# A change to a kernel

A Trainium2 kernel in Tile. Each change is traced through the code before it is run; then its result is given, and at the end why.

## The inputs

From the reference program:

~~~python
D_MODEL = 1024
BATCH = 1
SEQ = 1024
DEPTH = 1
CHUNK = 64
N_ATTN_HEADS = 8
HEAD_DIM = 64
ATTN_WIDTH = N_ATTN_HEADS * HEAD_DIM
CONV_GROUPS = 8
CONV_WIDTH_CH = 512
CONV_K = 3
Q_BLOCK = 128
FFN_HIDDEN = int(math.ceil(8 * D_MODEL / 3 / 256) * 256)
RMS_EPS = 1e-6
_COLS = [ATTN_WIDTH, ATTN_WIDTH, ATTN_WIDTH, N_ATTN_HEADS,
         CONV_WIDTH_CH, CONV_WIDTH_CH, CONV_WIDTH_CH,
         D_MODEL, D_MODEL]
IN_COLS = sum(_COLS)
_SPLITS = list(np.cumsum(_COLS)[:-1])
kernel_name = "hybrid_shortconv_fox_sandwich_block"
_drawn_inputs = setup_inputs
def setup_inputs(seed: int = 0) -> dict:
    key = jax.random.key(seed)
    ks = jax.random.split(key, 12)
    f32 = jnp.float32
    def nrm(k, shape, fan_in):
        return jax.random.normal(k, shape, f32) * (fan_in ** -0.5)
    def gain(k):
        return 1.0 + 0.05 * jax.random.normal(k, (DEPTH, D_MODEL), f32)
    return {
        "x": jax.random.normal(ks[0], (BATCH, SEQ, D_MODEL), f32),
        "norm_mix_pre": gain(ks[1]),
        "norm_mix_post": gain(ks[2]),
        "w_in": nrm(ks[3], (DEPTH, D_MODEL, IN_COLS), D_MODEL),
        "b_f": 2.0 + 0.5 * jax.random.normal(ks[4], (DEPTH, N_ATTN_HEADS), f32),
        "conv_w": nrm(ks[5], (DEPTH, CONV_K, CONV_WIDTH_CH), CONV_K),
        "w_branch": nrm(ks[6], (DEPTH, 2, ATTN_WIDTH, D_MODEL), ATTN_WIDTH),
        "w_out": nrm(ks[7], (DEPTH, D_MODEL, D_MODEL), D_MODEL),
        "norm_ffn_pre": gain(ks[8]),
        "norm_ffn_post": gain(ks[9]),
        "w_gate_up": nrm(ks[10], (DEPTH, D_MODEL, 2 * FFN_HIDDEN), D_MODEL),
        "w_down": nrm(ks[11], (DEPTH, FFN_HIDDEN, D_MODEL), FFN_HIDDEN),
    }
def setup_inputs(seed=0):
    import zlib
    import numpy as np
    out = dict(_drawn_inputs(seed))
    spreads = {}
    factors = {}
    for name, (base, spread) in spreads.items():
        noise = np.random.default_rng([zlib.crc32(name.encode()), seed]).standard_normal(out[name].shape)
        drawn = base * np.exp(spread * noise) if base else spread * noise
        out[name] = __import__('jax').numpy.asarray(drawn.astype(out[name].dtype))
    for name, factor in factors.items():
        out[name] = (out[name] * factor).astype(out[name].dtype)
    return out
~~~

## The kernel

This version passes the check below. Parts that the changes do not touch are left out, as marked.

~~~python
from collections import defaultdict, deque
from contextlib import ExitStack
from types import SimpleNamespace
import concourse.bass as bass
import concourse.tile as tile
from concourse import mybir
from concourse.masks import make_identity, make_upper_triangular
from concourse._compat import with_exitstack
F32 = mybir.dt.float32
F32R = mybir.dt.float32r
AF = mybir.ActivationFunctionType
ALU = mybir.AluOpType
PSUM = bass.MemoryType.PSUM
DRAM = bass.MemoryType.DRAM
P = 128
S = 1024
D = 1024
KT = D // P
ST = S // P
NC = 512
H = 8
HD = 64
AW = 512
FH = 2816
NF = FH // P
NK = NF // 2
NG = (NK + 1) // 2
EPS = 1e-6
BIG = 1e30
C_Q, C_K, C_V = 0, 512, 1024
C_GB, C_GC, C_HC = 1544, 2056, 2568
C_GATE_C, C_GATE_A = 3080, 4104
VF = AW + H
TAIL = 4
NPRE = 10
# ... lines 36 to 53 left out
):
    n1, n2 = slice(0, NC), slice(NC, S)
    engines = ("tensor", "vector", "scalar", "gpsimd", "sync")
    strict = [()]
    class InOrder:
        def __init__(self, name):
            self.name, self.engine = name, getattr(bass_nc, name)
        def __getattr__(self, name):
            def call(*args, **kw):
                ins = getattr(self.engine, name)(*args, **kw)
                if self.name in strict[0] and ins is not None:
                    tc.keep_in_program_order(ins)
                return ins
            return call
# ... lines 68 to 77 left out
    def pool(name, bufs=1, side="left", space=None):
        kw = dict(name=name, bufs=bufs)
        if space is not DRAM:
            kw["reuse_waits"] = "tile"
        if space is not None:
            kw["space"] = space
        else:
            kw["side"] = side
        stack = ExitStack()
        ctx.callback(stack.close)
        return stack.enter_context(tc.tile_pool(**kw)), stack.close
    def f32(ap):
        return ap.bitcast(F32)
    def add(o, a, b):
        nc.vector.tensor_tensor(o, a, b, op=ALU.add)
    def sub(o, a, b):
        nc.vector.tensor_tensor(o, a, b, op=ALU.subtract)
    def mul(o, a, b):
        nc.vector.tensor_tensor(o, a, b, op=ALU.mult)
    def copy(o, a):
        nc.scalar.activation(o, a, AF.Copy)
    def split(hi, lo, src):
        copy(hi, src)
        sub(lo, src, f32(hi))
    def mm3(ps, a, b, start, stop, **kw):
        ah, al = a
        bh, bl = b
        nc.tensor.matmul(ps, ah, bh, start=start, stop=False, **kw)
        nc.tensor.matmul(ps, ah, bl, start=False, stop=False, **kw)
        nc.tensor.matmul(ps, al, bh, start=False, stop=stop, **kw)
    cpool, _ = pool("const")
    stat, _ = pool("stat", 4, side="right")
    dpool, _ = pool("dram", space=DRAM)
    c_dram = dpool.tile([H, S], F32, name="c_dram")
    v_dram = dpool.tile([S, AW], F32, name="v_dram")
    x2_dram = dpool.tile([S, D], F32, name="x2_dram")
    qk_dram = [dpool.tile([2, P, S], F32, name=f"qk_dram{j}") for j in range(4)]
    ya_dram = [dpool.tile([P, S], F32, name=f"ya_dram{m}") for m in range(4)]
    a_dram = {
        o: [dpool.tile([2, P, NC], F32, name=f"a_dram{o}{g}") for g in range(NG)]
        for o in ("A11", "A12", "A22", "S1", "S2", "S3", "S4")
    }
    pre_dram = [dpool.tile([2, P, NC], F32, name=f"pre_dram{f}") for f in range(NPRE)]
    ri_dram = [dpool.tile([2, S], F32, name=f"ri_dram{j}") for j in range(4)]
    wt_dram = [dpool.tile([2, 4, P, 2, NC], F32, name=f"wt_dram{n}") for n in range(2)]
    w22_dram = dpool.tile([2, 4, P, NC], F32, name="w22_dram")
    sg_dram = [dpool.tile([2, P, S], F32, name=f"sg_dram{d}") for d in range(8)]
    ident = cpool.tile([P, P], F32, name="ident")
    make_identity(bass_nc, ident)
    tri = cpool.tile([P, P], F32, name="tri")
    make_upper_triangular(bass_nc, tri)
    ones = cpool.tile([P, P], F32, name="ones")
    nc.vector.memset(ones, 1.0)
    mask = cpool.tile([P, P], F32, name="mask")
    cw = cpool.tile([P, 3, 4], F32, name="cw")
    bf = cpool.tile([P, H], F32, name="bf")
    ff = cpool.tile([P, ST, H], F32, name="ff")
    def pad(p, columns, name):
        p.tile([P, columns], F32, name=name, bufs=1)
    gcol = cpool.tile([P, KT], F32, name="gcol")
    pad(stat, 24, "pad_s")
    def bcast_row(row, p, **kw):
        g = p.tile([P, row.shape[-1]], F32, **kw)
        nc.sync.dma_start(g, row.partition_broadcast(P))
        return g
    def st_tile(name, w=1):
        return stat.tile([P, w], F32, tag=name, name=name)
    def rms_scale(ssq, rest=None, tile_=st_tile, w=1, between=None):
        va, sq, r0 = (tile_(n, w) for n in ("va", "sq", "r0"))
        eps = EPS if rest is None else rest
        nc.vector.tensor_scalar(va, ssq, 1.0 / D, eps, op0=ALU.mult, op1=ALU.add)
        if rest is None:
            nc.scalar.activation(sq, va, AF.Sqrt)
        else:
            nc.scalar.activation(sq, ssq, AF.Sqrt, scale=1.0 / D, bias=rest)
        if between:
            between()
# ... lines 155 to 158 left out
        else:
            mul(t0, r0, va)
            mul(t0, t0, r0)
        nc.vector.tensor_scalar(t0, t0, -0.5, 1.5, op0=ALU.mult, op1=ALU.add)
        mul(r1, r0, t0)
        return r1
    zp, z_close = pool("z", side="right")
    def z_tile(name, dt=F32, w=S):
        return zp.tile([P, S], dt, tag="z", name=name, bufs=2)[:, :w]
    h_pool, h_close = pool("h1", side="right")
    def h_pair(name, shape):
        return [h_pool.tile(shape, F32R, name=f"{name}{t}") for t in "hl"]
# ... lines 171 to 179 left out
    def load_x(st):
        xt = ax.tile([P, D], F32, tag="x", name="xt", bufs=3)
        rows = x2d[st * P : (st + 1) * P, :]
        for c in (n1, n2) if st == 0 else (slice(0, D),):
            nc.sync.dma_start(xt[:, c], rows[:, c])
        return xt
    wrs = []
    def b12_tile():
        return ap.tile([P, NC + P], F32, tag="b12", name="b12", bufs=2)
    def load_wv():
        k = len(wrs)
        if k < 4:
            wr = ax.tile([P, VF], F32, tag="wr", name="wr", bufs=4)
        else:
            wr = b12_tile()[:, :VF] if k < 6 else z_tile("wr", w=VF)
        nc.sync.dma_start(wr, win[k * P : (k + 1) * P, C_V : C_V + VF])
        wrs.append(wr)
    strict[0] = engines
    gm = ax.tile([P, D], F32, name="gm")
    g8 = gm[:KT, :P]
    xq = deque([load_x(0)])
    nc.sync.dma_start(g8, norm_mix_pre[0].rearrange("(k p) -> k p", p=P))
    for _ in range(2):
        load_wv()
    xq.append(load_x(1))
    for _ in range(6):
# ... lines 206 to 208 left out
    wvh = av.tile([P, KT, VF], F32R, name="wvh")
    wvl = av.tile([P, KT, VF], F32R, name="wvl")
    def vs_tile():
        return av.tile([P, VF], F32, tag="vs", name="vs", bufs=2)
    for _ in range(2):
        vs_tile()
    spin = psa.tile([P, 2, NC], F32, tag="pv", name="spin", bufs=2)
    zero = ap.tile([P, 4, P], F32R, tag="b12h", name="zero", bufs=2)
# ... lines 217 to 219 left out
    def spins(n):
        for _ in range(n):
            nc.tensor.matmul(
                spin[:, 0, :], zero[:, 0, :], zero.rearrange("p a b -> p (a b)"),
                start=True, stop=True,
            )
    spins(7)
    gps = psa.tile([P, 4, P], F32, tag="mm", name="gps")[:, 0, :KT]
# ... lines 228 to 231 left out
    def wv_high(k):
        copy(wvh[:, k, :], wrs[k])
    def wv_low(k):
        sub(wvl[:, k, :], wrs[k], f32(wvh[:, k, :]))
    def norm_sum(st):
        xt = xq.popleft()
        hn = ap.tile([P, D], F32, tag="hn", name="hn", bufs=2)
        ssq = st_tile("ssq")
        nc.scalar.activation(hn, xt, AF.Square, accum_out=ssq)
        return xt, hn, ssq
    def norm_rest(st, xt, hn, rs):
        nc.vector.scalar_tensor_tensor(hn, xt, rs, gm, op0=ALU.mult, op1=ALU.mult)
        if st + 3 < ST:
            xq.append(load_x(st + 3))
        return hn
    def norm(st):
        xt, hn, ssq = norm_sum(st)
        return norm_rest(st, xt, hn, rms_scale(ssq))
    hraw = None
    def turn(st, hn):
# ... lines 252 to 255 left out
        for q in range(2):
            tp = psa.tile([P, 4, P], F32, tag="mm", name="tp")
# ... lines 258 to 261 left out
        if st < 4:
            if hraw is None:
                hraw = av.tile([P, KT, NC], F32, name="hraw")
            ops = []
            for q, hb_ in enumerate((hB11, hB21)):
# ... lines 267 to 280 left out
                ops.append((hh, hl))
            def rest():
                for q in range(2):
                    if st > 1:
                        copy(hraw[:, 4 * q : 4 * q + 4, ss], tps[q])
                    else:
                        for k in range(4 * q, 4 * q + 4):
                            nc.scalar.activation(
                                hraw[:, k, ss], tps[q][:, k % 4, :], AF.Identity,
                                scale=gcol[:, k : k + 1],
                            )
            return ops, rest
        b12 = b12_tile()[:, :NC].rearrange("p (a b) -> p a b", b=P)
        b12h = ap.tile([P, 4, P], F32R, tag="b12h", name="b12h", bufs=2)
        b12l = ap.tile([P, 4, P], F32R, tag="b12l", name="b12l", bufs=2)
# ... lines 296 to 298 left out
        copy(b12, tps[0])
        def rest():
            t12, t34 = (
                z_tile(n).rearrange("p (t k s) -> p t k s", t=2, k=4) for n in ("t12", "t34")
            )
            sub(t12[:, 0], b12, hraw[:, 0:4, ss])
            sub(t12[:, 1], tps[1], t12[:, 0])
            sub(t34[:, 0], tps[1], b12)
            sub(t34[:, 1], hraw[:, 4:8, ss], t12[:, 1])
            split(*(t[:, :, :, ss] for t in hT12), t12)
            split(*(t[:, :, :, ss] for t in hT34), t34)
        return [(b12h, b12l), bot], rest
    hv = VF // 2
    def v_parts(ops, at):
        pv = psa.tile([P, 2, NC], F32, tag="pv", name="pv", bufs=2)
        def part(k, a, w):
            for n in range(2):
                nc.tensor.matmul(
                    pv[:, n, :hv], ops[k // 4][a][:, k % 4, :],
                    w[:, k, n * hv : (n + 1) * hv],
                    start=k == 0 and w is wvh and a == 0, stop=k == KT - 1 and w is wvl,
                )
# ... lines 321 to 329 left out
    def v_tile(st, ops):
        pv = psa.tile([P, 2, NC], F32, tag="pv", name="pv", bufs=2)
# ... lines 332 to 344 left out
    def v_out(st, pv):
        vs = vs_tile()
        copy(vs.rearrange("p (n c) -> p n c", n=2), pv[:, :, :hv])
        nc.gpsimd.dma_start(v_dram[st * P : (st + 1) * P, :], vs[:, :AW])
        flast.append((st, vs))
        if st:
            for t, x in flast:
                add(ff[:, t, :], x[:, AW:VF], bf)
            flast.clear()
    xt = xq.popleft()
    hn = ap.tile([P, D], F32, tag="hn", name="hn", bufs=2)
# ... lines 356 to 381 left out
    for st in range(ST):
        ops, rest = cur
        if st == 0:
            def second():
                nonlocal cur
                cur = turn(1, hn1)
            pv0 = v_parts(ops, {4: second})
            strict[0] = ("vector", "scalar", "gpsimd")
            sum2 = norm_sum(2)
            rest()
            hn = norm_rest(2, *sum2[:2], rms_scale(sum2[2]))
            v_out(0, pv0)
            nc.gpsimd.dma_start(bf, b_f[0].partition_broadcast(P))
            strict[0] = ()
            continue
        if st + 1 < ST:
# ... lines 398 to 400 left out
        if st + 3 == ST:
            ax_close()
            w0, w0_close = pool("w0", side="right")
            def w0_tile(tag, dt=F32R):
                return w0.tile([P, KT, P], dt, tag=tag, name=tag, bufs=1)
# ... lines 406 to 408 left out
        v_tile(st, ops)
        rest()
    av_close()
    ap_close()
    psa_close()
    wpool, _ = pool("w")
    def flat(t):
        return t.rearrange("p a b -> p (a b)")
    def kblk(t):
        return t.rearrange("p (a b) -> p a b", b=P)
    def wtile(tag, bufs, dt=F32, shape=(P, KT, P)):
        return wpool.tile(list(shape), dt, tag=tag, name=tag, bufs=bufs)
    def raw_t():
        return wtile("raw", 3)
    def hi_t():
        return wtile("hi", 4, F32R)
    def lo_t():
        return wtile("lo", 3, F32R)
    def s4_t():
        return wtile("s4", 1, F32, (P, 4, P))
    def s4h_t():
        return wtile("s4h", 2, F32R, (P, 4, P))
    def s4l_t():
        return wtile("s4l", 2, F32R, (P, 4, P))
    def kmaj(src):
        return src.rearrange("(k p) m -> p k m", p=P)
    LO, UP = slice(0, 4), slice(4, 8)
    def prep_first(src1, there=None):
        if there is None:
            r1 = raw_t()
            nc.sync.dma_start(r1, kmaj(src1))
            h1, l1 = hi_t(), lo_t()
            split(h1, l1, r1)
        else:
            r1, h1, l1 = there
        return dict(A11=(h1[:, LO], l1[:, LO]), A12=(h1[:, UP], l1[:, UP])), r1
# ... lines 445 to 494 left out
    def prep_pair(src1, src2):
        w, r1 = prep_first(src1)
        return {**w, **prep_rest(src2, r1)}
    def prep_rest_alone(src1, src2):
        r1 = raw_t()
        nc.sync.dma_start(r1, kmaj(src1))
        return prep_rest(src2, r1)
    def bank(psp, name):
        return psp.tile([P, NC], F32, tag="mm", name=name)
    def prod(ps, w, b, first):
        (ah, al), (bh, bl) = w, b
        kw = {} if first else dict(skip_group_check=True)
        for k in range(4):
            mm3(
                ps,
                (ah[:, k, :], al[:, k, :]),
                (bh[:, k, :], bl[:, k, :]),
                first and k == 0,
                k == 3,
                **kw,
            )
    def t_(tmp, name):
        return tmp.tile([P, NC], F32, tag=name, name=name)
    def strassen_first(w, hb, psp, tmp):
        b1 = bank(psp, "b1")
        prod(b1, w["A11"], hb[B11], True)
        p1 = t_(tmp, "c21")
        copy(p1, b1)
        prod(b1, w["A12"], hb[B21], False)
        return b1, p1
    def strassen(w, hb, psp, tmp, p1=None, steps=None):
        def add_(*args):
            if steps is None:
                return add(*args)
            strict[0] = ("vector",)
            add(*args)
            strict[0] = ()
            next(steps)
        b1 = None
        if p1 is None:
            b1 = bank(psp, "b1")
            prod(b1, w["A11"], hb[B11], True)
            p1 = t_(tmp, "c21")
            copy(p1, b1)
        b2, b3 = bank(psp, "b2"), bank(psp, "b3")
        prod(b2, w["S2"], hb[T2], True)
        c12 = t_(tmp, "c12")
        add_(c12, p1, b2)
        prod(b3, w["S1"], hb[T1], True)
        c22 = t_(tmp, "c22")
        add(c22, p1, b3)
        if b1 is not None:
            prod(b1, w["A12"], hb[B21], False)
        prod(b2, w["S3"], hb[T3], False)
        add(c22, c22, b2)
        prod(b3, w["S4"], hb[B22], False)
        add(c12, c12, b3)
        prod(b2, w["A22"], hb[T4], False)
        c21 = p1
        add_(c21, p1, b2)
        return b1, c12, c21, c22
    def wo_steps(k):
# ... lines 557 to 564 left out
        copy(h[:, 0], b[:, 1])
        strict[0] = ("vector",)
        sub(a[:, 0], a[:, 1], a[:, 0])
        sub(a[:, 1], b[:, 1], a[:, 1])
# ... lines 569 to 572 left out
        sub(b[:, 0], b[:, 0], b[:, 1])
        strict[0] = ()
        for n, t in enumerate(both):
            yield
            h = flat(w0_tile("h0")).rearrange("p (a b) -> p a b", a=2)
            copy(h, t)
            strict[0] = ("vector",)
            sub(t.bitcast(F32R), t, f32(h))
            strict[0] = ()
            nc.gpsimd.dma_start(wt_dram[n][0, k], f32(h))
            nc.gpsimd.dma_start(wt_dram[n][1, k], t)
        yield
    class Pairs:
        def __init__(self, srcs, prep=None):
            self.srcs = deque(srcs)
            self.q = deque()
            self.prep = prep or prep_pair
        def get(self):
            while self.srcs and len(self.q) < 2:
                self.q.append(self.prep(*self.srcs.popleft()))
            return self.q.popleft()
    t0_, t0_close = pool("att0")
    cs_ = t0_.tile([P, H, ST], F32, name="cs_")
    for _ in range(2):
        t0_.tile([P, 2 * ST], F32, tag="rsum", name="rsum", bufs=2)
    rows4 = t0_.tile([P, 4, S], F32, tag="rows4", name="rows4", bufs=1)
    pp, pp_close = pool("p", 2)
    pst, pst_close = pool("pst", space=PSUM)
    psm, psm_close = pool("psm", 6, space=PSUM)
    def wcols(c0):
        return win[:, c0 : c0 + P]
# ... lines 604 to 610 left out
    def forget_sums():
        tmp = s4_t().rearrange("p a b -> p (a b)").rearrange("p (n s h) -> n p s h", n=8, s=ST)
        names = ["na", "ea", "u1", "ln", "d1", "ru", "logf", "pre"]
        def ft(name):
            return tmp[names.index(name)]
# ... lines 616 to 627 left out
        nc.vector.reciprocal(ru, u1)
        mul(d1, d1, ru)
        add(ln, ln, d1)
        logf = ft("logf")
# ... lines 632 to 637 left out
    def forget_store(logf, pre):
        cps = bank(psm, "cps")[:, : ST * H].rearrange("p (s h) -> p s h", s=ST)
        nc.tensor.matmul(cps, tri, logf, start=True, stop=False)
        nc.tensor.matmul(cps, ones, pre, start=False, stop=True)
        nc.vector.tensor_copy(cs_, cps.rearrange("p s h -> p h s"))
        ctp = bank(psm, "ctp")[:, :P]
        nc.tensor.transpose(ctp[: H * ST, :], cs_.rearrange("p h s -> p (h s)"), ident)
        cT = t_(pp, "so")[: H * ST, :P]
        nc.vector.tensor_copy(cT, ctp[: H * ST, :])
        nc.gpsimd.dma_start(c_dram.rearrange("h (s p) -> (h s) p", p=P), cT)
    def cb_of(j, e, again=False):
        key = j, e, again
        if key not in cbs:
            if j % 2 and not again:
                cbs[key] = t1.tile([P, S], F32, tag="cb", name="cb", bufs=2)
            else:
                cbs[key] = rows4[:, e]
            nc.sync.dma_start(cbs[key], c_dram[2 * j + e].partition_broadcast(P))
        return cbs[key]
    cbs, qks, stacks, vs_, rsums = {}, {}, {}, {}, {}
    def k_load(j):
        kl = flat(lo_t()) if j % 2 else z_tile("kl", F32R)
        nc.sync.dma_start(f32(kl), qk_dram[j][1])
        qks[j] = [None, kl]
    def q_load(j):
        qks[j][0] = flat(raw_t()) if j else z_tile("q0")
        nc.sync.dma_start(qks[j][0], qk_dram[j][0])
    def qk_tiles(j):
        stacks[j] = flat(hi_t()), flat(lo_t()), flat(hi_t()), qks[j][1]
    def split_q(j, c):
        qq, (qh, ql, _, _) = qks[j][0], stacks[j]
        nc.scalar.activation(qh[:, c], qq[:, c], AF.Copy, scale=-0.125)
        return lambda: nc.vector.scalar_tensor_tensor(
            ql[:, c], qq[:, c], -0.125, f32(qh[:, c]), op0=ALU.mult, op1=ALU.subtract
        )
    def split_k(j, c):
        _, _, kh, kl = stacks[j]
        copy(kh[:, c], f32(kl[:, c]))
        if c.stop == S:
            return lambda: sub(kl, f32(kl), f32(kh))
    def load_v(j):
        if j:
            t = t1.tile([P, ST, P], F32, tag="v", name="v", bufs=2)
        else:
            t = z_tile("v0").rearrange("p (s c) -> p s c", c=P)
        nc.sync.dma_start(
            t, v_dram[:, j * P : (j + 1) * P].rearrange("(s p) c -> p s c", p=P)
        )
        vs_[j] = t
    def qk(j, i):
# ... lines 688 to 690 left out
        sps = [pss.tile([P, 2, NC], F32, tag="S", name="sp", bufs=2) for _ in range(1 + wide)]
# ... lines 692 to 703 left out
    def groups(t):
        rows_ = steps[t][1]
        if len(rows_) == 1:
            return [[(rows_[0], 0)], [(rows_[0], 1)]]
        return [[(i, 0), (i, 1)] for i in rows_]
    def row_of(j, i, e):
        return cb_of(j, e, j == 3 and i > 3)
    def mask_of(t, i):
        j = steps[t][0]
        for e in range(2):
            c = row_of(j, i, e)[:, i * P : (i + 1) * P]
            nc.gpsimd.tensor_tensor(c, c, mask, op=ALU.add)
    def p_tile(t, e):
        if (t, e) not in ps_:
            if t == 1:
                ps_[t, e] = flat(wtile("sx", 1) if e else raw_t())
            else:
                ps_[t, e] = (
                    t1.tile([P, S], F32, tag="p", name="pt", bufs=2) if t % 2 else rows4[:, 2 + e]
                )
        return ps_[t, e]
    def p_cols(t, i, e):
        o = sum(x + 1 for x in steps[t][1] if x > i) * P
        return p_tile(t, e)[:, o : o + (i + 1) * P]
# ... lines 728 to 745 left out
    def expo(t, i, e):
        c = e * ST + i
        pt = p_cols(t, i, e)
        nc.scalar.activation(
            pt, pt, AF.Exp, bias=nms.pop((t, i, e)), scale=-1.0,
            accum_out=rsums[steps[t][0]][:, c : c + 1],
        )
    def turn_bank(t, e, half, engine):
# ... lines 754 to 757 left out
        if (t, e) not in ptTs:
            ptTs[t, e] = (
                t1.tile([P, ST, P], F32, tag="pT", name="ptT", bufs=4)
# ... lines 761 to 763 left out
        tps = pss.tile([P, 4, P], F32, tag="T", name="tps", bufs=2)
# ... lines 765 to 769 left out
        def drain():
            if engine == "ACT":
                copy(o, a)
            else:
                nc.vector.tensor_copy(o, a)
# ... lines 775 to 777 left out
    NU = len(steps)
    sps, nms, ps_, ptTs = {}, {}, {}, {}
    def step_qk(t):
        j, rows_ = steps[t]
        if j not in rsums:
            rsums[j] = t0_.tile([P, 2 * ST], F32, tag="rsum", name="rsum", bufs=2)
        for i in rows_:
            sps[t, i] = qk(j, i)
    def last_pair(w):
        mb, ma = (pst.tile([P, NC], F32, tag=t, name=t) for t in ("mb", "ma"))
        def pr(ps, a, b, first):
            prod(ps, w[a], h1b[b], first)
        c21, c12, c22, c11 = (t_(pp, n) for n in ("c21", "c12", "c22", "so"))
# ... lines 791 to 836 left out
    for ij, (kind, j, _, _) in enumerate(jobs):
# ... lines 838 to 841 left out
        if ij < 2:
            if ij == 0:
                strict[0] = ("vector", "scalar", "sync")
                heads = [
                    prep_first(wcols(a), t) for (_, _, a, _), t in zip(jobs, ((r0, h0, l0), None))
# ... lines 847 to 850 left out
                for n, (w, _) in enumerate(heads):
                    b1, b2 = bank(psm, "b1"), bank(psm, "b2")
                    p1, c11 = t_(pp, "c21"), t_(pp, "so")
                    prod(b1, w["A11"], h1b[B11], True)
# ... lines 855 to 865 left out
                nc.sync.dma_start(cw, conv_w[0].rearrange("t (c p) -> p t c", p=P))
                strict[0] = ()
            (w, r1), (c11, p1, _) = heads[ij], firsts[ij]
            w = {**w, **(prep_rest(wcols(jobs[ij][3]), r1) if ij else rest0)}
            if ij == 1:
                pairs.q.append(pairs.prep(*pairs.srcs.popleft()))
            _, c12, c21, c22 = strassen(w, h1b, psm, pp, p1)
        elif ij < len(jobs) - 1:
            if ij == 12:
# ... lines 875 to 878 left out
            if ij in (8, 10, 12, 14):
                wo_it = wo_steps((ij - 8) // 2)
            c11, c12, c21, c22 = strassen(
                pairs.get(), h1b, psm, pp, steps=wo_it if 8 <= ij < 16 else None
            )
        else:
            w = pairs.get()
            psm_close()
            strict[0] = engines
            pss, pss_close = pool("pss", space=PSUM)
            c11, c12, c21, c22 = last_pair(w)
        if kind == "qk":
            so = c11
            if ij > 1:
                so = pp.tile([P, NC], F32, tag="so", name="so")
# ... lines 894 to 896 left out
        elif kind == "z":
            zt = z_tile("zt")
            mul(zt[:, n1], c21, c11)
            mul(zt[:, n2], c12, c22)
            zts[j] = zt
        elif kind == "gb":
            for m, parts in ((j, (c11, c12)), (j + 1, (c21, c22))):
                zt = zts.pop(m)
                for n in range(2):
                    o = n * NC
                    ot = pp.tile([P, NC], F32, tag="so", name="ot")
# ... lines 908 to 910 left out
                    for t in (1, 0):
# ... lines 912 to 916 left out
                        )
                    mul(ot, ot, parts[n])
                    nc.gpsimd.dma_start(ya_dram[m][:, o : o + NC], ot)
        else:
            so = c11
            strict[0] = ()
            if ij < len(jobs) - 1:
                so = pp.tile([P, NC], F32, tag="so", name="so")
# ... lines 925 to 933 left out
    um = um_pool.tile([P, KT, S], F32, name="um")
    yq, yq_close = pool("yq", side="right")
    yb_pool, yb_close = pool("yb", side="right")
    yb = yb_pool.tile([P, 4, S], F32, name="yb")
    tp_, tp_close = pool("att3")
    def halves_of(n, name="y"):
        return [
            yq.tile([P, 4, NC], F32R, tag=f"y{t}{n}", name=f"{name}{t}{n}", bufs=1) for t in "hl"
        ]
    ya2 = [halves_of(n) for n in range(2)]
    def sg_tile():
        return tp_.tile([P, NC], F32, tag="sg", name="sg", bufs=4)
    t1, t1_close = pool("att1")
    for _ in range(2):
        t1.tile([P, S], F32, tag="p", name="pt", bufs=2)
    strict[0] = engines
    yas = {}
    def load_ya(n, m):
        yr = (wtile("sx", 1) if (n, m) == (1, 0) else raw_t()).rearrange(
            "p (m a) b -> p m (a b)", m=2
        )
        for x in range(2):
            nc.sync.dma_start(yr[:, x], ya_dram[m + x][:, (n1, n2)[n]])
            yas[n, m + x] = yr[:, x]
    def halve(hi, lo, src):
        copy(hi, src)
        return lambda: sub(lo, src, f32(hi))
    def split_ya(n, m):
        yh, yl = ya2[n]
        return halve(yh[:, m, :], yl[:, m, :], yas.pop((n, m)))
    was, sgs = {}, {}
    def load_wa(d):
        was[d] = s4_t()
        nc.sync.dma_start(
            was[d], w_branch[0, 0][:, d * P : (d + 1) * P].rearrange("(k p) m -> p k m", p=P)
        )
    def load_sg(d):
        for n, ns in enumerate((n1, n2)):
            sgs[d, n] = sg_tile()
            nc.sync.dma_start(sgs[d, n], sg_dram[d][0][:, ns])
    def split_wa(d):
        wh, wl = s4h_t(), s4l_t()
        r, was[d] = was[d], (wh, wl)
        return halve(wh, wl, r)
    def branch_a(d, n, psp, tag):
        ns = (n1, n2)[n]
        ps = psp.tile([P, NC], F32, tag=tag, name="pba")
        wh, wl = was[d]
        for k in range(4):
            mm3(
                ps, (wh[:, k, :], wl[:, k, :]), (ya2[n][0][:, k, :], ya2[n][1][:, k, :]),
                k == 0, k == 3,
            )
            yield None if k < 3 else lambda: mul(um[:, d, ns], sgs[d, n], ps)
    FILL = [(d, n) for n in range(2) for d in range(2)]
    FILL += [(d, n) for d in range(2, 6) for n in range(2)] + [(6, 0)]
    def filler():
        for d, n in FILL:
            yield from branch_a(d, n, pst, "mb")
    invs, rbs = {}, {}
    def inverse(j):
        invs[j] = st_tile("ri", 2 * ST)
        nc.vector.reciprocal(invs[j], rsums[j])
    def inverse_rows(j, psp, tag, bufs=1):
        tr = psp.tile([P, 4, P], F32, tag=tag, name="tr", bufs=bufs)[: 2 * ST, 0, :]
        nc.tensor.transpose(tr, invs[j], ident)
        def drain():
            rT = t1.tile([2 * ST, P], F32, tag="rT", name="rT", bufs=2)
            nc.vector.tensor_copy(rT, tr)
            for e in range(2):
                nc.sync.dma_start(
                    ri_dram[j][e].rearrange("(i p) -> i p", p=P), rT[e * ST : (e + 1) * ST, :]
                )
            rb = rbs[j] = tp_.tile([P, S], F32, tag="rb", name="rb", bufs=1)
            for e in range(2):
                nc.sync.dma_start(
                    rb[e * HD : (e + 1) * HD, :], ri_dram[j][e].partition_broadcast(HD)
                )
        return drain
    po = [None]
    def pv_pair(t):
        j, rows_ = steps[t]
        k0 = 0
        for i in rows_:
            if i % 4 == 3:
                po[0] = pst.tile([P, 4, P], F32, tag="ma", name="po")
# ... lines 1020 to 1034 left out
    def divide(j, n):
        ns = (n1, n2)[n]
        mul(yb[:, j, ns], yb[:, j, ns], rbs[j][:, ns])
    fill = filler()
    units = {7: 2, 8: 2, 9: 4, 10: 4, 11: 4}
# ... lines 1040 to 1043 left out
    def load_kv(j):
        cb_of(j, 0)
        cb_of(j, 1)
        k_load(j)
        load_v(j)
    def load_wb(k):
        wbr[k] = flat(wtile("sx", 1) if k == 3 else raw_t())
        nc.sync.dma_start(wbr[k], w_branch[0, 1][k * P : (k + 1) * P, :])
    def split_wb(k):
        wbh.append(flat(hi_t()))
        wbl.append(z_tile("wbl", F32R) if k == 1 else flat(lo_t()))
        return halve(wbh[k], wbl[k], wbr[k])
    def do(f, *args):
        return lambda: f(*args)
    cuts, at = defaultdict(list), defaultdict(list)
# ... lines 1059 to 1092 left out
    for t in range(2, NU + 2):
# ... lines 1094 to 1121 left out
        lows = [f for f in (g() for g in cuts.pop(t, ())) if f]
        muls = [m for m in (next(fill, None) for _ in range(units.get(t, 0))) if m]
        if t == NU:
            while muls:
# ... lines 1126 to 1151 left out
    held, held_close = pool("held", 2, space=PSUM)
    bank(held, "held")
    psm, psm_close = pool("psm2", 6, space=PSUM)
    t1_close()
    def yb_split(n, ks):
        ns = (n1, n2)[n]
        for k in ks:
            split(yb2[n][0][:, k, :], yb2[n][1][:, k, :], yb[:, k, ns])
    for m in branch_a(KT - 1, 0, psm, "mm"):
        pass
    for n in range(2):
        nc.scalar.activation(sgs[KT - 1, n], sgs[KT - 1, n], AF.Sigmoid)
    m()
    yb2 = [halves_of(0)]
    for m in branch_a(KT - 2, 1, psm, "mm"):
        pass
    yb_split(0, (0, 1))
    m()
    for m in branch_a(KT - 1, 1, psm, "mm"):
        pass
    divide(3, 0)
# ... lines 1173 to 1176 left out
    yb_split(1, range(4))
    strict[0] = ()
    yb_close()
    wo_pool, wo_close = pool("wo", side="right")
    def wide_op(p, name, n=1):
        shape = [P, 4, NC] if n == 1 else [P, n, 4, NC]
        return [p.tile(shape, F32R, tag=f"{name}{t}", name=f"{name}{t}", bufs=1) for t in "hl"]
    def load_sum(op, n, x):
        for t, o in enumerate(op):
            nc.gpsimd.dma_start(f32(o), wt_dram[n][t, :, :, x, :].rearrange("k p c -> p k c"))
    w22 = t0_.tile([P, 2, 4, NC], F32R, tag="rows4", name="w22", bufs=1)
# ... lines 1188 to 1193 left out
    def load_wo(row, c):
        wr = raw_t().rearrange("p a b -> p (a b)").rearrange("p (a b) -> p a b", a=2)
        nc.sync.dma_start(
            wr, wout_d[row * P : (row + 2) * P, c].rearrange("(k p) c -> p k c", p=P)
        )
        return wr
    def um_of(p):
        s0, s1 = (slice((2 * p + t) * P, (2 * p + t + 1) * P) for t in range(2))
        return um[:, :, s0], um[:, :, s1]
    def halves(hi, lo, src):
        copy(hi, src)
        return lambda: sub(lo, src, f32(hi))
    def um_first(p, tiles):
        h1, l1 = tiles()
        return (
            dict(A11=(h1[:, LO], l1[:, LO]), A12=(h1[:, UP], l1[:, UP])),
            halves(h1, l1, um_of(p)[0]),
        )
    def um_sums(p):
        a1, a2 = um_of(p)
        sx = wtile("sx", 1)
        sub(sx[:, UP], a1[:, LO], a2[:, LO])
        add(a2[:, LO], a2[:, LO], a2[:, UP])
        sub(sx[:, LO], a2[:, LO], a1[:, LO])
        return sx
    def um_x(sx, tiles):
        hx, lx = tiles()
        return dict(S2=(hx[:, LO], lx[:, LO]), S3=(hx[:, UP], lx[:, UP])), halves(hx, lx, sx)
    def um_2(p):
        h2, l2 = hi_t(), lo_t()
        return (
            dict(S1=(h2[:, LO], l2[:, LO]), A22=(h2[:, UP], l2[:, UP])),
            halves(h2, l2, um_of(p)[1]),
        )
    def um_4(p, sx):
        s4 = s4_t()
        sub(s4, um_of(p)[0][:, UP], sx[:, LO])
        h4, l4 = s4h_t(), s4l_t()
        return dict(S4=(h4, l4)), halves(h4, l4, s4)
    def from_raw():
        return tuple(raw_t().bitcast(F32R) for _ in range(2))
    ops0 = {}
    def um_ops0():
        w, low = um_first(0, from_raw)
        low()
        ops0.update(w)
        sx = um_sums(0)
        w, low = um_x(sx, lambda: (raw_t().bitcast(F32R), lo_t()))
        ops0.update(w)
        w, low2 = um_2(0)
        ops0.update(w)
        w, low4 = um_4(0, sx)
        ops0.update(w)
        return low, low2, low4
    for n in range(2):
        ns = slice(n * NC, (n + 1) * NC)
        for d in range(KT):
            ds_ = slice(d * P, (d + 1) * P)
            sg = sg_tile()
            nc.sync.dma_start(sg, sg_dram[d][1, :, ns])
            if d == KT - 1:
                strict[0] = ("scalar",)
                nc.scalar.activation(sg, sg, AF.Sigmoid)
                strict[0] = ()
            ps = psm.tile([P, NC], F32, tag="mm", name="pbb")
            for k in range(4):
# ... lines 1260 to 1263 left out
                )
            mul(sg, sg, ps)
            add(um[:, d, ns], um[:, d, ns], sg)
            if n == 0 and d < 4:
                op, half = (w11, w21)[d // 2], slice(d % 2 * 2, d % 2 * 2 + 2)
# ... lines 1269 to 1277 left out
    held_close()
    psm, psm_close = pool("psm3", 8, space=PSUM)
    tp_close()
    fp, fp_close = pool("f", 2)
    w4 = halves_of(1, "w")
    for t, (o, q) in enumerate(zip(w4, (nc.sync, nc.gpsimd))):
# ... lines 1284 to 1286 left out
    def es_tile(name, w=2):
        return es.tile([P, w], F32, tag=f"{name}{w}", name=name, bufs=2)
    nc.sync.dma_start(gcol, norm_ffn_pre[0].rearrange("(k p) -> p k", p=P))
    strict[0] = engines
    nc.scalar.activation(warm, ones[:, 0:1], AF.Sqrt)
    for low in lows:
        low()
    class Rows:
        def __init__(self, p):
            self.p = p
            self.s2 = es_tile("s2", 4)
            self.c, self.hn = {}, {}
        def square(self, t, n, c):
            nc.scalar.activation(
                um_of(self.p)[0][:, LO], kblk(c), AF.Square,
                accum_out=self.s2[:, 2 * n + t : 2 * n + t + 1],
            )
            self.c[t, n] = c
        def scale(self, between=None):
            ssq = es_tile("ssq")
            add(ssq, self.s2[:, 0:2], self.s2[:, 2:4])
            self.rs = rms_scale(ssq, None, es_tile, 2, between)
        def load_g(self):
            self.gpo = flat(raw_t() if self.p < 3 else wtile("sx", 1))
            nc.sync.dma_start(self.gpo, norm_mix_post[0].partition_broadcast(P))
            if self.p < 3:
                self.x1 = flat(raw_t())
                nc.sync.dma_start(self.x1, x2d[self.rows(1), :])
        def rows(self, t):
            return slice((2 * self.p + t) * P, (2 * self.p + t + 1) * P)
        def residual(self):
            self.x2 = [z_tile("x2") for _ in range(2)]
            for t in range(2):
                for n, ns in enumerate((n1, n2)):
                    nc.vector.scalar_tensor_tensor(
                        self.x2[t][:, ns], self.c[t, n], self.rs[:, t : t + 1],
                        self.gpo[:, ns], op0=ALU.mult, op1=ALU.mult,
                    )
                    if t == 0 or self.p == 3:
                        nc.gpsimd.dma_start(
                            self.x2[t][:, ns], x2d[self.rows(t), ns], accum_op=ALU.add
                        )
                if t == 1 and self.p < 3:
                    add(self.x2[t], self.x2[t], self.x1)
        def squares(self, *ts):
            if not self.hn:
                self.ssq = es_tile("ssq")
            for t in ts:
                nc.gpsimd.dma_start(x2_dram[self.rows(t), :], self.x2[t])
                self.hn[t] = flat(raw_t())
                nc.scalar.activation(
                    self.hn[t], self.x2[t], AF.Square, accum_out=self.ssq[:, t : t + 1]
                )
        def normed(self, between=None):
            rs = self.rs = rms_scale(self.ssq, None, es_tile, 2, between)
            return lambda: [
                nc.scalar.activation(self.hn[t], self.x2[t], AF.Copy, scale=rs[:, t : t + 1])
                for t in range(2)
            ]
        def turn(self):
            both = slice(2 * self.p * P, (2 * self.p + 2) * P)
            for q in range(4):
                tp = psm.tile([P, 2, 2 * P], F32, tag="mm", name="tp")
# ... lines 1350 to 1360 left out
    def f_src(f):
        return wgu[:, f * P : (f + 1) * P], wgu[:, FH + f * P : FH + (f + 1) * P]
    fw = {}
    def f_load(f):
        if f in (5, 6):
            fw[f] = [(s4h_t if f == 5 else s4l_t)() for _ in range(2)]
            for n, t in enumerate(fw[f]):
                nc.sync.dma_start(f32(t), kmaj(f_src(f)[0][n * NC : (n + 1) * NC]))
            return
        fw[f] = raw_t()
        nc.sync.dma_start(fw[f], kmaj(f_src(f)[0]))
    def f_split(f):
        f_halves(f)()
    def f_halves(f):
        r = fw[f]
        h, l = hi_t(), lo_t()
        if f in (5, 6):
            lows = [halves(h[:, c], l[:, c], f32(x)) for c, x in zip((LO, UP), r)]
            low = lambda: [x() for x in lows]
        else:
            low = halves(h, l, r)
        fw[f] = dict(A11=(h[:, LO], l[:, LO]), A12=(h[:, UP], l[:, UP]))
        return low
    def f_a(f):
        b1 = bank(psm, "b1")
        prod(b1, fw[f]["A11"], hb[B11], True)
        p1 = t_(fp, "c21")
        copy(p1, b1)
        nc.gpsimd.dma_start(pre_dram[f][0], p1)
        fw[f]["b1"] = b1
    def f_b(f):
        w = fw.pop(f)
        prod(w["b1"], w["A12"], hb[B21], False)
        c11 = t_(fp, "c12")
        copy(c11, w["b1"])
        nc.gpsimd.dma_start(pre_dram[f][1], c11)
    def both_hi_lo():
        return hi_t(), lo_t()
    hb = []
    def hb_split(n):
        op = wide_op(wo_pool, ("w11", "w21")[n])
        hb.append(op)
        lows = [
            halves(*(t[:, k : k + 2] for t in op), um[:, 4 * n + k : 4 * n + k + 2, n1])
            for k in (0, 2)
        ]
        def low():
            for x in lows:
                x()
        return low
    w = ops0
    prev = None
    for p in range(4):
        more = p < 3
        new = {}
        b2, b3, b1 = (bank(psm, n) for n in ("b2", "b3", "b1"))
        p1, c12, c22 = (t_(fp, n) for n in ("c21", "c12", "c22"))
        prod(b1, w["A11"], wob[B11], True)
        copy(p1, b1)
# ... lines 1420 to 1484 left out
    h3, h4 = halves_of(0, "h"), halves_of(1, "h")
    hb += [h22, *([t[:, b] for t in h12] for b in range(2)), h3, h4]
    def h2_sums(sl):
        a = slice(sl * P, (sl + 1) * P)
# ... lines 1489 to 1496 left out
        for op, x in ((h3, (b22, b12)), (h4, (b21, u[:, 1]))):
            w = t_(fp, "c22").rearrange("p (k s) -> p k s", k=4)
            sub(w, *x)
            srcs.append((*(t[:, :, a] for t in op), w))
        srcs.append((*(t[:, :, a] for t in h22), b22))
        yield
        lows = [halves(*x) for x in srcs]
        yield
        for low in lows:
            low()
        yield
    for f in (2, 3, 5, 6):
        f_load(f)
    f_a(0)
    prev.residual()
    f_split(2)
    f_a(1)
    low_f = f_halves(3)
    sums = h2_sums(0)
    next(sums)
    next(sums)
    low_f()
    next(sums)
    f_b(0)
    next(sums)
    f_load(4)
    f_a(2)
    prev.squares(0, 1)
    f_b(1)
    sums = h2_sums(1)
    next(sums)
    scaled = prev.normed(lambda: next(sums))
    low_f = f_halves(4)
    f_a(3)
    scaled()
    low_f()
    next(sums)
    f_b(2)
    next(sums)
    low_f = f_halves(5)
    f_b(3)
    prev.turn()
    low_f()
    f_load(7)
    f_a(4)
    f_split(6)
    sums = h2_sums(2)
    next(sums)
    next(sums)
    f_a(5)
    next(sums)
    next(sums)
    f_b(4)
    f_load(8)
    f_split(7)
    f_a(6)
    sums = h2_sums(3)
    next(sums)
    next(sums)
    f_b(5)
    f_load(9)
    f_split(8)
    next(sums)
    next(sums)
    f_a(7)
    nc.scalar.activation(warm, prev.rs[:, 1:2], AF.Silu)
    f_b(6)
    f_split(9)
    f_a(8)
    f_b(7)
    f_a(9)
    f_b(8)
    f_b(9)
    es_close()
    strict[0] = ()
    wd = wdn.rearrange("(k h p) d -> h p k d", h=2, p=P)
    def pairs_of(t):
        return flat(t).rearrange("p (a b) -> p a b", a=2)
    def y_slot(f):
        return um[:, 4 * (f // 2 % 2) + f % 2, :]
    def y_sums(k):
        y1, y2 = y_slot(2 * k), y_slot(2 * k + 1)
        u = um[:, 4 * (k % 2) + 2 : 4 * (k % 2) + 4, :].rearrange("p a (b c) -> p (a b) c", b=2)
        ops = dict(A11=y1[:, n1], A12=y2[:, n1], A22=y2[:, n2])
        ops |= {f"S{n + 1}": u[:, n] for n in range(4)}
        add(ops["S1"], y1[:, n2], ops["A22"])
        sub(ops["S3"], ops["A11"], y1[:, n2])
        sub(ops["S2"], ops["S1"], ops["A11"])
        sub(ops["S4"], ops["A12"], ops["S2"])
        for o, t in ops.items():
            nc.gpsimd.dma_start(a_dram[o][k // 2][k % 2], t)
    rest = Pairs([f_src(f) for f in range(NPRE)], prep_rest_alone)
    whole = Pairs([f_src(f) for f in range(NPRE, NF)])
    for f in range(NF):
        if f < NPRE:
            g1 = z_tile("c11")
            p1 = t_(fp, "c21") if f else g1[:, n2]
            g1 = g1[:, n1]
            nc.gpsimd.dma_start(p1, pre_dram[f][0])
            nc.gpsimd.dma_start(g1, pre_dram[f][1])
            _, g2, u1_, u2 = strassen(rest.get(), hb, psm, fp, p1)
        else:
            g1, g2, u1_, u2 = strassen(whole.get(), hb, psm, fp)
        if f == NPRE - 1:
            whole.q.append(whole.prep(*whole.srcs.popleft()))
        yf = y_slot(f)
        sgs = z_tile("sgf")
        for g, u, ns in ((g1, u1_, n1), (g2, u2, n2)):
            sg = sgs[:, ns]
            strict[0] = ("scalar",) if f == 0 else ()
            nc.scalar.activation(sg, g, AF.Silu)
            strict[0] = ()
            mul(yf[:, ns], sg, u)
        if f % 2:
            y_sums(f // 2)
        if f == NF - 2:
            ra, rb = pairs_of(raw_t()), pairs_of(raw_t())
            nc.sync.dma_start(ra, a_dram["A11"][0].rearrange("k p c -> p k c"))
            nc.sync.dma_start(rb, wd[0][:, 0:2, n1])
            down0 = [(pairs_of(hi_t()), pairs_of(lo_t())) for _ in range(2)]
            split(*down0[0], ra)
            split(*down0[1], rb)
    fp_close()
    t0_close()
    wo_close()
    yq_close()
    gp, gp_close = pool("g")
    for _ in range(4):
        gp.tile([P, D], F32, tag="x2", name="x2t", bufs=4)
    tl = [gp.tile([P, 2, NC], F32, name=f"tl{g}") for g in range(3)]
    gfo = bcast_row(norm_ffn_post[0], gp, name="gfo")
    tk = [gp.tile([P, 2, NC], F32, name=f"tk{g}") for g in range(NG)]
    tl += [gp.tile([P, 2, NC], F32, name=f"tl{g}") for g in range(3, NG)]
    count = {"raw": 0, "ops": 1}
    SETS = TAIL
    def cut(t, g):
        return t[:, : min(2, NK - 2 * g)]
    def g_tile(tag, bufs, dt=F32):
        return gp.tile([P, 2, NC], dt, tag=tag, name=tag, bufs=bufs)
    def d_raw():
        count["raw"] += 1
        n = count["raw"]
        return pairs_of(raw_t()) if n < 3 or n % 2 else g_tile("graw", 4)
    def d_ops():
        n = count["ops"] % SETS
        count["ops"] += 1
        hi = [
            pairs_of(hi_t()) if 2 * n + x < 4 else g_tile("ghi", 2 * SETS - 4, F32R)
            for x in range(2)
        ]
        lo = [
            pairs_of(lo_t()) if 2 * n + x < 3 else g_tile("glo", 2 * SETS - 3, F32R)
            for x in range(2)
        ]
        return (hi[0], lo[0]), (hi[1], lo[1])
    def load_w(h, cols, g, t=None):
        t = cut(d_raw() if t is None else t, g)
        nc.sync.dma_start(t, wd[h][:, 2 * g : min(2 * g + 2, NK), cols])
        return t
    def moving(o, g):
        k, l = cut(tk[g], g), cut(tl[g], g)
        if o == "B11":
            load_w(0, n1, g, k)
            return k, None
        if o == "B21":
            w = load_w(1, n1, g)
            def then():
                if g == 0:
                    load_w(0, n1, g, k)
                sub(k, load_w(0, n2, g), k)
            return w, then
        if o == "T1":
            def then():
                load_w(1, n2, g, l)
                sub(k, l, k)
            return k, then
        if o == "B22":
            def then():
                load_w(0, n1, g, l)
                sub(l, k, l)
            return l, then
        if o == "T2":
            return k, lambda: sub(k, load_w(1, n1, g), k)
        return l if o == "T3" else k, None
    def prep_down(a, b, g):
        ra = cut(d_raw(), g)
        nc.sync.dma_start(
            ra, a_dram[a][g].rearrange("k p c -> p k c")[:, : min(2, NK - 2 * g)]
        )
        rb, then = moving(b, g)
        ha, hb_ = d_ops()
        ha, hb_ = (tuple(cut(t, g) for t in x) for x in (ha, hb_))
        split(*ha, ra)
        split(*hb_, rb)
        if then is not None:
            then()
        return ha, hb_
    prods = [
        ("A11", "B11"), ("A12", "B21"), ("S1", "T1"), ("S4", "B22"),
        ("S2", "T2"), ("S3", "T3"), ("A22", "T4"),
    ]
    jobs_d = deque([(a, b, g) for a, b in prods for g in range(NG)][1:])
    ready = deque([down0])
    def get_down():
        while jobs_d and len(ready) < 3:
            ready.append(prep_down(*jobs_d.popleft()))
        return ready.popleft()
    def banks():
        return [bank(psm, "pd") for _ in range(4)]
    def down(acc, ops, k, sl, start, stop, first):
        (ah, al), (bh, bl) = ops
        ss = slice(sl * P, (sl + 1) * P)
        kw = {} if first else dict(skip_group_check=True)
        mm3(
            acc[sl], (ah[:, k, ss], al[:, k, ss]), (bh[:, k, :], bl[:, k, :]),
            start, stop, **kw,
        )
# ... lines 1714 to 1731 left out
    def quarter(slot):
        return [um[:, slot + sl // 2, (sl % 2) * NC : (sl % 2 + 1) * NC] for sl in range(4)]
    p1, c22, c11, c12 = (quarter(s_) for s_ in (4, 6, 0, 2))
    def wide(name, w=4):
        return gp.tile([P, w], F32, name=name)
    sums = {n: wide(f"sum_{n}") for n in ("c11", "c12", "c22", "c21", "both", "rest")}
    pad(gp, 80, "pad_g")
    def sq_scale(o, c, key, sl):
        junk = gp.tile([P, NC], F32, tag="junk", name="junk", bufs=2)
        nc.scalar.activation(junk, c, AF.Square, accum_out=sums[key][:, sl : sl + 1])
        mul(o, c, gfo[:, n1 if key in ("c11", "c21") else n2])
    def load_x2(tile_):
        xt = gp.tile([P, D], F32, tag="x2", name="x2t", bufs=4)
        nc.sync.dma_start(xt, x2_dram[tile_ * P : (tile_ + 1) * P, :])
        return xt
    def finish(tile_, xt, rs, parts):
        for ns, c in parts:
            nc.vector.scalar_tensor_tensor(c, c, rs, xt[:, ns], op0=ALU.mult, op1=ALU.add)
            nc.sync.dma_start(o2d[tile_ * P : (tile_ + 1) * P, ns], c)
    rs0, xts0 = [], []
    def rows_0(sl):
        if sl == 0:
            for t in range(4):
                xts0.append(load_x2(t))
                sq_scale(c12[t], c12[t], "c12", t)
            add(sums["both"], sums["c11"], sums["c12"])
            rs0.append(rms_scale(sums["both"], None, wide, 4))
        finish(sl, xts0[sl], rs0[0][:, sl : sl + 1], ((n1, c11[sl]), (n2, c12[sl])))
    xts1 = []
    def rows_1(sl):
        xts1.append(load_x2(4 + sl))
        sq_scale(c22[sl], c22[sl], "c22", sl)
        if sl == 3:
            nc.vector.tensor_scalar(
                sums["rest"], sums["c22"], 1.0 / D, EPS, op0=ALU.mult, op1=ALU.add
            )
    def last(sl):
        sq_scale(p1[sl], xb[sl], "c21", sl)
        one = slice(sl, sl + 1)
        rs = rms_scale(sums["c21"][:, one], sums["rest"][:, one])
        finish(4 + sl, xts1[sl], rs, ((n2, c22[sl]), (n1, p1[sl])))
    def to(dst, how, *src):
        return lambda sl: how(dst[sl], *(t[sl] for t in src))
# ... lines 1775 to 1791 left out
_INS = [
# ... lines 1793 to 1795 left out
_OUTS = [((1, S, D), "float32")]
def kernel(**inputs):
# ... lines 1798 to 1806 left out
    for name in _INS:
        a = _np.ascontiguousarray(inputs[name])
        arrays[f"in_{name}_dram"] = a
        args.append(
            nc.dram_tensor(
# ... lines 1812 to 1814 left out
    for i, (shape, dtype) in enumerate(_OUTS):
        dt = _mybir.dt.from_np(_np.dtype(dtype))
        args.append(nc.dram_tensor(f"out_{i}_dram", shape, dt, kind="ExternalOutput").ap())
# ... lines 1818 to 1822 left out
~~~

## The check

Each version is built for the chip and then run in the instruction-level simulator with its race detector on. The run must end, and the outputs must be finite and agree with the reference within bounds. A version can fail by a data race, a semaphore race, a deadlock, NaN or inf, wrong values, a read of memory that it has not written, or a refusal by the build. The simulator fills memory that was never written with NaN and refuses most reads of bytes that still belong to an earlier tile. Tile gives a tile its slot at its first write; tiles of one tag take their slots in the order in which the code first writes them, while other ready work may be reordered; a deadlock over slots is found when the kernel is built.

## Change 1, to the kernel above

~~~diff
--- before.py
+++ after.py
@@ -1594,7 +1594,11 @@
             g1 = g1[:, n1]
             nc.gpsimd.dma_start(p1, pre_dram[f][0])
             nc.gpsimd.dma_start(g1, pre_dram[f][1])
-            _, g2, u1_, u2 = strassen(rest.get(), hb, psm, fp, p1)
+            strict[0] = ("vector",) if f < 2 else ()
+            w = rest.get()
+            if f:
+                strict[0] = ()
+            _, g2, u1_, u2 = strassen(w, hb, psm, fp, p1)
         else:
             g1, g2, u1_, u2 = strassen(whole.get(), hb, psm, fp)
         if f == NPRE - 1:
@@ -1603,10 +1607,10 @@
         sgs = z_tile("sgf")
         for g, u, ns in ((g1, u1_, n1), (g2, u2, n2)):
             sg = sgs[:, ns]
-            strict[0] = ("scalar",) if f == 0 else ()
+            strict[0] = ("scalar", "vector") if f == 0 else ()
             nc.scalar.activation(sg, g, AF.Silu)
+            mul(yf[:, ns], sg, u)
             strict[0] = ()
-            mul(yf[:, ns], sg, u)
         if f % 2:
             y_sums(f // 2)
         if f == NF - 2:
~~~

### Trace

1. The diff, in order.
 - Hunk 1, first line: at f = 0 and f = 1, `strict[0]` becomes `("vector",)` before `rest.get()`. It touches the preparation of `rest`: tags `raw`, `sx`, `hi`, `lo`, `s4`, `s4h`, `s4l`.
 - Hunk 1, `if f: strict[0] = ()`: at f = 1 the strictness ends before `strassen`. At f = 0 it stays on through `strassen`, covering banks b2 and b3 and tiles c12, c22 and c21.
 - Hunk 2: at f = 0 the two Silu activations and the two `mul(yf[:, ns], sg, u)` are strict. The `mul` moves above `strict[0] = ()`. No shape, index or operand changes.

2. Hunk 2. The Silu writes `sg` and then `mul` reads it. Scalar order is Silu(g1), Silu(g2), and vector order is mul 1, mul 2. Each mul needs only its own Silu and the results of `strassen`, all earlier in the code. `y_slot(0)` is `um[:, 0, :]`, with the same bytes and writer as before. No cycle arises here, and the data edges are still tracked.

3. What strictness does. `InOrder.call` passes each vector instruction to `tc.keep_in_program_order(ins)`. The strict vector instructions therefore form one chain in code order, and an add can no longer overtake a preparation `sub` that is waiting for a slot.

4. First trip, f = 0. `Pairs.get` runs `while self.srcs and len(self.q) < 2`, with an empty queue. It prepares item 0, then item 1, and pops item 0. Both preparations are written before `strassen(0)`, all under `("vector",)`. The vector chain is: preparation 0, preparation 1, then the adds of strassen(0).

5. Question: does preparation 1 need a slot that only strassen(0) frees? `prep_rest` is left out. It must yield S1 to S4 and A22, since `strassen` indexes those names with `rest.get()` alone. The printed counterpart for the output product has `um_x` (S2, S3 from one `sx` tile), `um_2` (S1, A22 with `hi_t(), lo_t()`) and `um_4` with `s4h_t(), s4l_t()`. If `prep_rest` has the same form, it takes two `lo` tiles per item. Two items then take four, while `lo_t` has `bufs` 3. The `hi` tag needs four of four, and `s4h` and `s4l` need two of two, so those fit.

6. Which earlier tiles hold `lo` slots? `f_split(9)` and its predecessors wrote A11/A12 lows, read by `f_a` and `f_b` up to `f_b(9)`. All of that precedes this loop, so these slots clear without help. The fourth new `lo` tile, the second of item 1, must then take the slot of item 0's first `lo` tile, or of another item 0 low.

7. Who reads item 0's lows last? In `strassen`, with `p1` given:
 - `prod(b2, S2)`, then `add_(c12, p1, b2)`
 - `prod(b3, S1)`, then `add(c22, p1, b3)`
 - `prod(b2, S3)`, then `add(c22, c22, b2)`
 - `prod(b3, S4)`, then `add(c12, c12, b3)`
 - `prod(b2, A22)`

 S3 accumulates into b2, so it may not start until the c12 add has read b2. A22 may not start until the second c22 add has read b2. A tile holding S2/S3 or S1/A22 therefore stays held until at least one vector add of strassen(0) has run.

8. Close the loop. The low `sub` of item 1 (vector) waits for the release of item 0's `lo` tile. The release waits for the S3 or A22 product, and the product waits for `add_(c12, p1, b2)` or the c22 add. With `steps is None`, `add_` simply calls `add`, and `strict[0]` is still `("vector",)`, so that add is chained behind the low `sub` of item 1. This is a cycle. In the old code `strict[0]` was `()` here and the add could go first.

9. Is the two-`lo` count supported elsewhere? The opening jobs prepare, under vector strictness, `heads` with one pool `lo` (the other is `l0`). `rest0` is evidently prepared there too, though its lines are left out. The second `prep_rest` comes only after `strict[0] = ()`. That fits three slots. A form with fewer `lo` tiles, or with S1 and S2 sharing one tile, would escape the cycle; the left-out body keeps that open.

10. f = 1. `rest.get()` prepares item 2 strictly. Its lows wait for item 0's and item 1's tiles. Item 1's S3 product needs a strassen(1) add, which is not strict at f = 1 and may overtake. With item 1 holding two of three `lo` slots, this trip is safe because of `if f: strict[0] = ()`.

11. Other risks. `p1` at f = 0 is `g1[:, n2]`, written by DMA and read by the adds through tracked edges. The `raw`, `sx` and `s4` slots are freed by preparation work already earlier in the chain. Operands are unchanged, so no new legality question arises.

12. Weighing. Nothing points to a race or to changed values, since an added order removes no wait. The first fault expected is the slot cycle of step 8 at f = 0, found when the kernel is built. It rests on the two `lo` tiles per item inferred in steps 5 and 9. The forecast is a deadlock.

Verdict before the run: it deadlocks (chance of passing: 20 in 100).

### Result

The version deadlocked.

~~~text
DeadlockException: Deadlock detected!
Tile c21_7420 (needed by I-7421, InstDMACopy from kernel.py::63) is waiting for a slot of tag 'c21' (without tag= or offset=, a tile's tag is its name) of pool 'f' (bufs=2); all of that tag's slots are held by c21_7209, c21_7320.
Tile raw_7214 (needed by I-7215, InstDMACopy from kernel.py::63) is waiting for a slot of tag 'raw' (without tag= or offset=, a tile's tag is its name) of pool 'w' (bufs=3); all of that tag's slots are held by raw_7112, raw_7114, raw_7212.
Tile lo_7125 (needed by I-7127, InstTensorTensor from kernel.py::63) is waiting for a slot of tag 'lo' (without tag= or offset=, a tile's tag is its name) of pool 'w' (bufs=3); all of that tag's slots are held by lo_7099, lo_7103, lo_7121.
If the tiles on a line above must be live at the same time, raise bufs= for their tag or give some of them another tag.
  line 1822, in kernel: with _tile.TileContext(nc) as tc:
~~~

## Trying a fix

Step 8 found it: lo_7125, needed by I-7127, a vector instruction, waits while lo_7099, lo_7103 and lo_7121 fill tag 'lo' (bufs=3). The line `if f:` keeps the releasing adds behind it; removing that guard frees them while both preparations stay strict.

~~~diff
--- before.py
+++ after.py
@@ -1597,6 +1597,5 @@
             strict[0] = ("vector",) if f < 2 else ()
             w = rest.get()
-            if f:
-                strict[0] = ()
+            strict[0] = ()
             _, g2, u1_, u2 = strassen(w, hb, psm, fp, p1)
         else:
~~~

At f = 0 the adds of `strassen` can again precede item 1's waiting low `sub`, so item 0's products finish and release its `lo` tiles. The two multiplications stay chained ahead of item 2's preparation, which can wait on strassen(1), whose adds are free. No count or space changes. The left-out order inside `prep_rest` is the remaining risk, and a small one; a pass is likely. Chance of passing: 86 in 100.

The patched version passed the check.

The run confirms that the build can order the instructions once `strassen` is no longer strict at f = 0; the patched version was not run on a chip. The patch cures the fault. It gives up the order kept on the adds of strassen(0), a part of the change. Which low those adds release rests on the left-out `prep_rest`, as in step 8. Hunk 2 passed along with the rest and was not tested alone.

## Why change 1 failed

Vector instructions kept in program order must not put a wait for a slot ahead of a vector instruction for which the release of that slot waits. The rule comes from `tc.keep_in_program_order(ins)` and the holders that the message lists. Before the change `strict[0]` was `()` at this call, so the adds of `strassen` could pass a waiting preparation. Which product reads the awaited low last is likely as step 7 has it, since `prep_rest` is left out.

On a chip. The build stops while the instructions are being ordered, so no program exists and nothing reaches a chip.

The trace in hindsight. Step 8 decided it, and it holds. Steps 5 and 9 rested on the left-out `prep_rest`, inferred from the `um_` functions and the opening jobs. The message supports the count: three holders and one tile waiting fit four `lo` tiles for two items, which speaks against the form with fewer tiles that step 9 left open. Step 10's reading of f = 1 agrees with the patched version, which keeps the preparation strict at f = 0 too, clears it before `strassen`, and passes.

To carry over. When a change keeps one engine's instructions in program order across a prefetch and the computation after it, count the slots that the prefetched items need. If an instruction kept in that order waits for a slot that is freed only after a later instruction of the same order, the build deadlocks.
